# A change to a kernel

A Trainium2 kernel in raw Bass. Each change is traced through the code before it is run; then its result is given, and at the end why.

## The inputs

From the reference program:

~~~python
D_MODEL = 1024
BATCH = 1
SEQ = 1024
DEPTH = 1
N_MIXERS = 2
N_HYENA_LAYERS = (DEPTH + N_MIXERS - 1) // N_MIXERS
N_NA_LAYERS = DEPTH // N_MIXERS
GRID_W = 64
RMS_EPS = 1e-6
HY_SHORT_CONV = 3
HY_EMB_DIM = 33
HY_N_BANDS = (HY_EMB_DIM - 1) // 2
HY_FILTER_WIDTH = 64
HY_FAST_DECAY_PCT = 0.3
HY_SLOW_DECAY_PCT = 1.5
HY_DECAY_TARGET = 1e-2
NA_HEADS = 16
NA_HEAD_DIM = D_MODEL // NA_HEADS
NA_KH = 8
NA_KW = 16
FFN_HIDDEN = -(-8 * D_MODEL // (3 * 256)) * 256
CTX_LEN = 256
GLA_HEADS = 4
GLA_DK = 128
GLA_DV = 256
GLA_KW = GLA_HEADS * GLA_DK
GLA_VW = GLA_HEADS * GLA_DV
GATE_RANK = 16
GATE_NORM = 16.0
CHUNK = 64
ROPE_BASE = 10000.0
POOL_WINDOWS = (2, 4, 8, 16)
POOL_GROUPS = 4
POOL_W = D_MODEL
POOL_GW = POOL_W // POOL_GROUPS
EPS = 1e-6
IN_SPLITS = (GLA_KW, GLA_KW, GLA_VW, GLA_VW, GATE_RANK, GATE_RANK, POOL_W, POOL_W, D_MODEL, D_MODEL)
D_IN = 2 * GLA_KW + 2 * GLA_VW + 2 * GATE_RANK + 2 * POOL_W + 2 * D_MODEL
_drawn_inputs = setup_inputs
def setup_inputs(seed=0):
    out = dict(first_inputs(seed))
    for name, value in second_inputs(seed + 1).items():
        if name != "x":
            out[name + "_2"] = value
    return out
def setup_inputs(seed=0):
    import zlib
    import numpy as np
    out = dict(_drawn_inputs(seed))
    spreads = {}
    factors = {'norm_mix': 2.866,
     'norm_ffn': 10.955,
     'norm_final': 7.892,
     'hy_b_in': 3.208,
     'hy_conv_b': 3.071,
     'hy_f_b1': 8.0,
     'hy_f_b2': 8.0,
     'hy_f_b3': 8.0,
     'hy_f_freq': 8.0,
     'hy_decay': 3.054,
     'b_mod_2': 4.713,
     'hy_b_out': 8.0,
     'ctx_2': 3.375,
     'gla_norm_g_2': 5.334,
     'pool_scale_2': 5.01}
    for name, (base, spread) in spreads.items():
        noise = np.random.default_rng([zlib.crc32(name.encode()), seed]).standard_normal(out[name].shape)
        drawn = base * np.exp(spread * noise) if base else spread * noise
        out[name] = __import__('jax').numpy.asarray(drawn.astype(out[name].dtype))
    for name, factor in factors.items():
        out[name] = (out[name] * factor).astype(out[name].dtype)
    return out
~~~

## The kernel

This version passes the check below. Parts that the changes do not touch are left out, as marked.

~~~python
from contextlib import ExitStack
import numpy as np
import concourse.bass as bass
from concourse import mybir
F32 = mybir.dt.float32
F32R = mybir.dt.float32r
ACT = mybir.ActivationFunctionType
ALU = mybir.AluOpType
ds = bass.ds
P = 128
D = 1024
T = 1024
KT = D // P
# ... lines 14 to 24 left out
HALF = N1 // 2
GROUPS = 16
# ... lines 27 to 33 left out
VEC = {}
# ... lines 35 to 39 left out
    VEC[_n] = _c
    _c += _w
NVEC = _c
# ... lines 43 to 48 left out
NCST = _c
# ... lines 50 to 97 left out
J0, N0, A0 = {}, {}, {}
# ... lines 99 to 112 left out
    A0[_name] = _a
# ... lines 114 to 116 left out
        self.eng, self.sem, self.n, self.base = eng, sem, 0, 0
# ... lines 118 to 122 left out
    def link(self, ins):
        self.do(ins)
        self.wait()
# ... lines 126 to 130 left out
def program(nc, d, out):
    ctx = ExitStack()
    with ctx:
        base = -(-nc.sbuf_base // 64) * 64
        def at(name, shape, offset, dt=F32):
            return nc.alloc_sbuf_tensor_at(name, shape, dt, offset=offset)
        def sem(name):
            return ctx.enter_context(nc.semaphore(name))
        o_vec = base
        o_cst = o_vec + NVEC * 4 + 8
        o_small = o_cst + NCST * 4
# ... lines 142 to 144 left out
        RH = o_wl + 8192
        RA = RH + 65536
        RX = RA + 65536
        RT = RX + 32768
        assert o_small + 568 <= o_raw and RT + 18880 <= nc.sbuf_usable_end
        K = 1024
        vec = at("vec", [P, NVEC], o_vec)
# ... lines 152 to 156 left out
        nv, nr, nq = (at(f"n{x}", [P, 16], o_small + 352 + 64 * k) for k, x in enumerate("vrq"))
        nc_ = at("nctx", [P, 3, 2], o_small + 544)
        cv, cr, cq = (nc_[:, k, :] for k in range(3))
        gfm = at("gfm", [P, 8], o_small)
# ... lines 161 to 164 left out
        A = at("A", [P, 2, KT, T], RA, F32R)
        X = at("X", [P, KT, T], RX)
        TT = [at(f"T{i}", [P, T], RT + 4 * K * i) for i in range(4)]
        feat = at("feat", [66, T], RA + 32 * K)
        fa = at("fa", [P, T], RA + 36 * K)
        fu = at("fu", [P, T], RA + 40 * K)
        fh = at("fh", [P, T], RA + 44 * K)
        fw1 = at("fw1", [66, P], RA + 8 * K)
        fw2 = at("fw2", [P, P], RA + 8 * K + 512)
        fw3 = at("fw3", [P, P], RA + 9 * K)
        crep = at("crep", [P, 2 * D], RA + 56 * K)
        mw = [at(f"mw{m}", [P, D], RA + 24 * K + 4 * K * m) for m in range(2)]
# ... lines 177 to 180 left out
        tap = [at(f"tap{u}", [P, T], (RX + 12 * K, RX + 16 * K, RA + 48 * K, RA + 52 * K)[u]) for u in range(4)]
        gsp = [at(f"gsp{u}", [P, T], RX + 20 * K + 4 * K * u) for u in range(2)]
        gacc = at("gacc", [P, T], RX + 28 * K)
        dftx = at("dftx", [P, P], RT + 16896)
        tcol = at("tcol", [P, 2, 2, N2], RT + 17408)
# ... lines 186 to 191 stand in the diff
        tabs = [at(f"tabs{u}", [P, T], RA + 56 * K + 4 * K * u) for u in range(2)]
        sn = [at(f"sn{u}", [P, KT, 2, HALF], RX + 4 * K * u) for u in range(2)]
        st_ = [at(f"st{u}", [P, T], RX + 8 * K + 4 * K * u) for u in range(2)]
        sa = [at("sa0", [P, T], RX + 16 * K), at("sa1", [P, T], RT + 12352), gsp[0], gsp[1]]
        kf = [at(f"kf{u}", [P, 7, HALF], (RT + 16448, RT + 12352, RT + 14144, o_wl + 4096, o_wl + 5888)[u]) for u in range(5)]
# ... lines 197 to 200 left out
        yi = [at(f"yi{u}", [P, T], (o_wh, o_wl, o_raw)[u]) for u in range(3)]
        YB = at("YB", [P, N2, T], RH)
        CX = at("CX", [P, KT, TC], RA + 56 * K)
        cxacc = at("cxacc", [P, TC], RA + 31 * K)
        HC = [at("HCH", [P, KT, TC], RA + 24 * K, F32R), at("HCL", [P, KT, TC], RA + 56 * K, F32R)]
        QT = at("QT", [P, T], RA)
        KTt = at("KT", [P, T], RA + 4 * K)
        BB = [at("BF", [P, T], RA + 8 * K), at("BB", [P, T], RA + 12 * K)]
        QD = [at("QF", [P, T], RA + 16 * K), QT]
        KD = [at("KF", [P, T], RA + 20 * K), KTt]
        KDT = [at("KFT", [P, NCH, P], RA + 32 * K), at("KBT", [P, NCH, P], RA + 36 * K)]
        ROT = [at("ROTQ", [P, T], RA + 32 * K), at("ROTK", [P, T], RA + 36 * K)]
        KDTC = at("KDTC", [P, 2, NCC, P], RA + 40 * K)
        KC = at("KC", [P, TC], RA + 42 * K)
        BBC = at("BBC", [P, 2, TC], RA + 43 * K)
        KDC = at("KDC", [P, 2, TC], RA + 45 * K)
        COS = at("COS", [P, T], RA + 47 * K)
# ... lines 218 to 238 left out
        ps = [ctx.enter_context(nc.psum_tensor(f"ps{s}", [P, 2 * 512], F32)) for s in range(4)]
# ... lines 240 to 248 left out
        const_in, vec_in, feat_in, filt_in = (sem(f"{x}_in") for x in ("const", "vec", "feat", "filt"))
        x_in = [sem(f"x_in{k}") for k in range(4)]
        raw_in = [sem("raw_in0"), sem("raw_in1")]
        hi_made, split_made = sem("hi_made"), sem("split_made")
        panel_done, aux_done = sem("panel_done"), sem("aux_done")
        evac = [sem(f"evac{s}") for s in range(4)]
        act_chain, dve_chain = sem("act_chain"), sem("dve_chain")
        ended = {e: sem(f"ended_{e}") for e in ("pe", "act", "dve")}
        def slot(phase, u):
            return (J0[phase] + u) % 4
        def turn(phase, u, i=0, per=0):
            return (J0[phase] + u) // 4 + i * (per // 4)
# ... lines 261 to 279 left out
        class NormSems:
            def __init__(self, tag, chain=True, split=True, tiles=True):
                self.sq, self.acc, self.r, self.rb = (sem(f"{x}_{tag}") for x in ("sq", "acc", "r", "rb"))
                if chain:
                    self.var, self.r0 = sem(f"var_{tag}"), sem(f"r0_{tag}")
                if tiles:
                    self.h = sem(f"h_{tag}")
                if split:
                    self.hi, self.lo = sem(f"hi_{tag}"), sem(f"lo_{tag}")
# ... lines 289 to 294 stand in the diff
        c_made, s_made = sem("c_made"), sem("s_made")
        sn_made = sem("sn_made")
        s1_out = [sem("s1_out0"), sem("s1_out1")]
        silu_c = sem("silu_c")
        mod_in = [sem(f"mod_in{m}") for m in range(2)]
        crep_in = vec_in
        mod_used = sem("mod_used")
# ... lines 302 to 314 stand in the diff
            b = 64 * (g % 2) + 32 * (g // 8) + g // 2 % 4
            return slice(b, b + 29, 4)
        skip_made, y_made, y_hi, y_lo = sem("skip_made"), sem("y_made"), sem("y_hi"), sem("y_lo")
        xr_in = sem("xr_in")
# ... lines 319 to 340 left out
        def vcol(name, j=0):
            return vec[:, ds(VEC[name] + j, 1)]
# ... lines 343 to 356 left out
        def heads_pe(pe, h, free, panel_mm):
# ... lines 358 to 375 left out
            pe.wait_ge(split_made, h * HP + (n0 + 1))
            begin(3)
            panel_mm(p(3), n0 % 2, H, T, 8).then_inc(panel_done, 1)
            pe.wait_ge(split_made, h * HP + (n0 + 2))
            begin(4)
            panel_mm(p(4), (n0 + 1) % 2, H, T, 8).then_inc(aux_done, 1)
            begin(5)
            for parts in (((0, whi), (1, whi)), ((0, wlo),)):
# ... lines 384 to 387 left out
                last.then_inc(panel_done if parts[0][1] is wlo else key_hi_used, 1)
            def values(u, act, tiles, t0):
                begin(u)
                for pair in (((0, 2), (1, 3)) if tiles == 4 else ((0,), (1,))):
                    for parts in (((0, whi), (1, whi)), ((0, wlo),)):
                        if u == 8 and parts[0][1] is wlo:
                            pe.wait_ge(split_made, h * HP + (n0 + 4))
# ... lines 395 to 404 left out
            values(10, HC, 2, 0).then_inc(panel_done, 2)
# ... lines 406 to 470 left out
        def heads_act(act, h, ch):
# ... lines 472 to 543 left out
            for u, dr, chunks in STATE_JOBS:
                act.wait_ge(aux_done, aux_at(h, u - 4))
                for c in chunks:
                    i_ = A_(SR[dr][:, c + (1, -1)[dr], :], p(u)[:, (c % 4) * DV:(c % 4 + 1) * DV], ACT.Copy,
                            scale=col[dr][:, 30 + c:31 + c])
# ... lines 549 to 726 left out
        def _(sp):
# ... lines 728 to 735 left out
            for k in range(2):
                sp.dma_start(X[:, k, :], xv[:, k, :]).then_inc((cx_in, x_in[0])[k], 16)
            for k in range(1, 4):
                sp.dma_start(X[:, 2 * k:2 * k + 2, :], xv[:, 2 * k:2 * k + 2, :]).then_inc(x_in[k], 16)
            panel(1, 1)
            sp.dma_start(cst[:, :], d["cst"]).then_inc(const_in, 16)
            for t, n in ((fw2, "fw2"), (fw3, "fw3")):
                sp.dma_start(t[:, :], d[n]).then_inc(filt_in, 16)
            def panels(lo, hi):
                assert lo >= 2 and (hi - lo) % 2 == 0
                with sp.Fori(0, (hi - lo) // 2) as i:
                    for u in range(2):
                        n = lo + u + i * 2
                        sp.wait_ge(split_made, n - 1)
# ... lines 750 to 757 left out
            sp.wait_ge(n1.lo, KT)
            sp.wait_ge(n1.acc, KT + 2)
            sp.dma_start(wtap[:, :], d["wtap"]).then_inc(filt_in, 16)
            for c in range(2):
                for r in range(2):
                    sp.dma_start(dec[HALF * c:HALF * c + HALF, 512 * r:512 * r + 512],
                                 d["dec"][HALF * r:HALF * r + HALF, 512 * c:512 * c + 512]).then_inc(filt_in, 16)
                    sp.dma_start(tcol[HALF * c:HALF * c + HALF, r, :, :].rearrange("p a m -> p (a m)"),
                                 d["cst"][HALF * r:HALF * r + HALF, CST["tneg"]:CST["tneg"] + 2 * N2]).then_inc(filt_in, 16)
                sp.dma_start(dftx[HALF * c:HALF * c + HALF, :],
                             d["cst"][HALF * (1 - c):HALF * (1 - c) + HALF, CST["dft_g"]:CST["dft_g"] + P]
                             ).then_inc(filt_in, 16)
            panels(4, 6)
            sp.wait_ge(split_made, 5)
# ... lines 772 to 783 left out
            def filter_in(g):
                if g >= 3:
                    sp.wait_ge(spec_gm, g - 2)
                sp.dma_start(gr[g % 3][:, :], g1r[g * P:(g + 1) * P, :]).then_inc(gr_in[g % 3][0], 16)
# ... lines 788 to 795 left out
            for n in ZPANELS:
                sp.wait_ge(split_made, n + 2)
# ... lines 798 to 807 left out
            sp.wait_ge(split_made, N0["sfwd"] + 2)
            panel(N0["sfwd"] + 3, (N0["sfwd"] + 3) % 2)
            for m in range(N2):
# ... lines 811 to 813 left out
                if m % 2 and m < 8:
                    n = N0["sfwd"] + 4 + m // 2
                    sp.wait_ge(split_made, n - 1)
                    panel(n, n % 2)
                if m == 11:
                    for u in range(2):
                        sp.wait_ge(g1_out[u], 16 * (N2 // 2))
                    sp.wait_ge(aux_done, A0["sfwd"] + sfwd_aux("norm"))
                    filter_in(0)
                    sp.wait_ge(kc_made, 16 + GROUPS * 64)
                    matrices(0)
                    sp.wait_ge(split_made, N0["wout"])
# ... lines 826 to 831 left out
            sp.wait_ge(aux_done, A0["sfwd"] + sfwd_aux("dft", PAIRS - 1, 1))
# ... lines 833 to 835 left out
            sp.wait_ge(panel_done, N0["wout"])
            matrices(3)
            filter_in(3)
            for g in range(GROUPS - 3):
                signal_in(g + 3)
                if g + 4 < GROUPS:
                    matrices(g + 4)
# ... lines 843 to 848 stand in the diff
            sp.wait_ge(ended["act"], 1)
            sp.wait_ge(ended["dve"], 1)
            sp.dma_start(X[:, :, :], xv).then_inc(xr_in, 16)
            panels(N0["wout"] + 2, N0["second"] + 1)
            sp.wait_ge(panel_done, N0["wout"] + 8)
# ... lines 854 to 863 left out
            def mixed_panels(lo, hi):
                for n in range(lo, hi):
                    for f in loads.get(n, ()):
                        modp(f)
                    sp.wait_ge(split_made, n - 1)
# ... lines 869 to 872 left out
            sp.wait_ge(panel_done, N0["down0"] + 8)
# ... lines 874 to 878 left out
            sp.wait_ge(panel_done, N0["up2"])
# ... lines 880 to 882 left out
            sp.wait_ge(aux_done, A0["ztap"] + 2 * N2)
            sp.dma_start(wup_h[:, :], d["wup"][:, 0:DK]).then_inc(wup_in, 16)
            n = N0["lrx"]
            for q in range(2):
                sp.wait_ge(split_made, n + q - 1)
                panel(n + q, (n + q) % 2)
            sp.wait_ge(panel_done, n)
# ... lines 890 to 899 left out
            for u in range(HP):
                sp.wait_ge(split_made, n + u - 1)
                panel(n + u, (n + u) % 2)
                if u == 2:
                    sp.wait_ge(nf1.h, KT)
                    sp.dma_start(xsv, X[:, :, :]).then_inc(x_spilled, 16)
# ... lines 906 to 908 left out
            with sp.Fori(1, HEADS - 1) as h:
                for u in range(HP):
                    sp.wait_ge(split_made, h * HP + (n + u - 1))
# ... lines 912 to 916 left out
            sp.wait_ge(split_made, n - 1)
# ... lines 918 to 925 left out
        def _(pool):
# ... lines 927 to 929 left out
            nc.gpsimd.tensor_tensor(wlo[:, 0, :, :], wraw[:, 0, :, :], whi[:, 0, :, :].bitcast(F32), ALU.subtract
                                    ).then_inc(split_made, 1)
            pool.wait_ge(split_made, 2)
            def pair(i, quick=False):
                for s in range(2):
                    pool.wait_ge(raw_in[s], i * 16 + 16)
                    pool.wait_ge(panel_done, i * 2 + s - 1)
# ... lines 937 to 940 left out
                    nc.gpsimd.tensor_tensor(wlo[:, s, :, :], wraw[:, s, :, :], whi[:, s, :, :].bitcast(F32),
                                            ALU.subtract).then_inc(split_made, 1)
            def rest(pairs_lo, pairs_hi):
                with pool.Fori(pairs_lo, pairs_hi) as i:
                    pair(i)
# ... lines 946 to 952 stand in the diff
            rest(N0["wout"] // 2, V_PANEL // 2)
            with pool.Fori(0, HEADS) as h:
                for q in range(HP // 2):
                    pair(h * (HP // 2) + (V_PANEL // 2 + q), quick=(q == 0))
            rest(V_PANEL // 2 + HEADS * HP // 2, NSPLIT // 2)
            if NSPLIT % 2:
                n = NSPLIT - 1
                pool.wait_ge(raw_in[0], (n // 2 + 1) * 16)
                pool.wait_ge(panel_done, n - 1)
                nc.gpsimd.tensor_copy(whi[:, 0, :, :], wraw[:, 0, :, :]).then_inc(hi_made, 1)
                pool.wait_ge(hi_made, n + 1)
                nc.gpsimd.tensor_tensor(wlo[:, 0, :, :], wraw[:, 0, :, :], whi[:, 0, :, :].bitcast(F32), ALU.subtract
                                        ).then_inc(split_made, 1)
        @block.tensor
        def _(pe):
            mm = nc.tensor.matmul
            def free(phase, u, i=0, per=0):
                q = turn(phase, u, i, per)
                if not (isinstance(q, int) and q == 0):
                    pe.wait_ge(evac[slot(phase, u)], q)
            def panel_mm(p, ws, act, width, nk, ready=None, order=range(KT), part=range(KT)):
                last = None
                step = min(512, width)
                for q, k in enumerate(order[:nk]):
                    if q not in part:
                        continue
                    if ready is not None:
                        pe.wait_ge(ready[0], ready[1] + q + 1)
                    for w, a in ((whi, 0), (whi, 1), (wlo, 0)):
                        for c in range(width // step):
                            last = mm(p[:, c * step:(c + 1) * step], w[:, ws, k, :],
                                      operand(act, a, k, c * step, step),
start=(q == 0 and w is whi and a == 0), stop=(q == nk - 1 and w is wlo))
                return last
            def panel_jobs(phase, trips, act, nk=8, ready=None, per=4, order=range(KT)):
                n0 = N0[phase]
                with pe.Fori(0, trips) as i:
                    for u in range(per):
                        pe.wait_ge(split_made, i * per + (n0 + u + 1))
                        free(phase, u, i, per)
                        panel_mm(ps[slot(phase, u)], (n0 + u) % 2, act, T, nk, ready, order).then_inc(panel_done, 1)
# ... lines 994 to 1009 left out
            def mlp(phase, u, w, src, ready):
                free(phase, u)
                pe.wait_ge(*ready)
# ... lines 1013 to 1017 left out
            def project(phase, u, ready=None, part=range(KT)):
                n = N0[phase] + u
                if part[0] == 0:
                    pe.wait_ge(split_made, n + 1)
                    free(phase, u)
                last = panel_mm(ps[slot(phase, u)], n % 2, H, T, 8, ready, part=part)
                if part[-1] == KT - 1:
                    last.then_inc(panel_done, 1)
# ... lines 1026 to 1032 left out
            pe.wait_ge(filt_in, 208)
# ... lines 1034 to 1101 left out
            for kind, *j in SFWD:
                if kind == "panel":
                    n = N0["sfwd"] + j[0]
                    o = sfwd_job("panel", j[0])
                    pe.wait_ge(split_made, n + 1)
                    free("sfwd", o)
                    panel_mm(ps[slot("sfwd", o)], n % 2, H, T, 8).then_inc(panel_done, 1)
# ... lines 1109 to 1126 left out
            def filter_spectra(g):
                pe.wait_ge(*landed(kf_in, g))
                pe.wait_ge(*landed(gr_in, g))
# ... lines 1130 to 1156 left out
            for g in range(GROUPS):
# ... lines 1158 to 1160 left out
                if g + 1 < GROUPS:
                    filter_spectra(g + 1)
            inverse(GROUPS - 1)
            pe.drain().then_inc(ended["pe"], 1)
            pe.wait_ge(const_in, 96)
            pe.wait_ge(spec_ev, GROUPS)
            for g in range(GROUPS - 3, GROUPS):
                pe.wait_ge(*y_stored(g))
            for o, (kind, *j) in enumerate(INV):
                p = ps[slot("inv", o)]
# ... lines 1171 to 1176 stand in the diff
                                      YB[:, m0 + 2 * u + h, c0:c0 + w], start=True, stop=True)
                else:
                    e, q = j[0], inv_rows(j[0])
                    pe.wait_ge(evac[slot("inv", q)], turn("inv", q) + 1)
# ... lines 1181 to 1187 stand in the diff
            norm_spread("norm2", n2, nr)
            for u in range(1, 3):
                project("second", u)
            f0 = 0
            for p, nf in enumerate(FPARTS):
                for u, (up_, trips) in enumerate(UPS[p]):
                    panel_jobs(up_, trips, H)
                    if len(UPS[p]) > 1:
                        if u == 0:
                            norm_sums("normc", (cxacc, ncx, KT + 2), width=TC)
                        else:
                            free("normcb", 0)
                            norm_spread("normcb", ncx, cr, TC)
                panel_jobs(f"down{p}", 2, A, nk=nf, ready=(ff_lo, f0))
                f0 += nf
            norm_sums("normf", (TT[2], nf1, KT + 1), (TT[3], n3, KT + 1))
            pe.wait_ge(split_made, N0["lrx"] + 1)
            free("lr", 0)
            ws = N0["lrx"] % 2
            pe.wait_ge(ncx.lo, KT)
            panel_mm(ps[slot("lr", 0)], ws, HC, TC, 8).then_inc(aux_done, 1)
            free("norm3", 0)
            norm_spread("norm3", n3, nr[:, 8:16])
            norm_spread("normf", nf1, nr[:, 0:8])
            free("lrx", 0)
            panel_mm(ps[slot("lrx", 0)], ws, H, T, 8, (n3.lo, 0)).then_inc(panel_done, 1)
# ... lines 1214 to 1218 left out
            for g in range(4):
                for u in range(4):
                    n = N0["pool"] + 4 * g + u
                    pe.wait_ge(split_made, n + 1)
                    free("pool", 6 * g + u)
                    panel_mm(ps[slot("pool", 6 * g + u)], n % 2, H, T, 8).then_inc(panel_done, 1)
# ... lines 1225 to 1234 left out
            panel_jobs("gb", 2, H)
            panel_jobs("mixb", 2, A, ready=(pb_lo, 0))
            panel_jobs("wout2", 2, H, ready=(m_lo, 0))
            norm_sums("norm4", (TT[2], n4, KT + 2))
            norm_spread("norm4", n4, nr)
        @block.scalar
        def _(act):
            A_ = nc.scalar.activation
            ch = Steps(act, act_chain)
            def square(n, src, k, ring=TT):
                act.wait_ge(n.acc, k + 1)
                A_(ring[k % 2][:, :], src, ACT.Square).then_inc(n.sq, 1)
            def rsqrt(n, w=8, v=nv, r=nr):
                act.wait_ge(n.var, 1)
                ch.link(A_(r[:, 0:w], v[:, 0:w], ACT.Ln))
                A_(r[:, 0:w], r[:, 0:w], ACT.Exp, scale=-0.5).then_inc(n.r0, 1)
            def norm_hi(n, hi, shift, ring=TT):
                for k in range(KT):
                    act.wait_ge(n.h, k + 1)
                    A_(hi(k), ring[k % 2][:, :], ACT.Identity, bias=shift(k)).then_inc(n.hi, 1)
            def h_hi(k):
                return H[:, 0, k, :]
            def gained_hi(n, src, dst, gain):
                A_(dst, src, ACT.Copy, scale=gain).then_inc(n.hi, 1)
            act.wait_ge(vec_in, 16)
            A_(nr[:, 0:1], vcol("norm_mix"), ACT.Copy, scale=vcol("norm_mix"))
            for k in range(KT):
                act.wait_ge(x_in[k // 2] if k else cx_in, 16)
                gained_hi(n1, X[:, k, :], H[:, 0, k, :], vcol("norm_mix", k))
# ... lines 1264 to 1270 stand in the diff
                act.wait_ge(arg_made, l + 1)
# ... lines 1272 to 1283 stand in the diff
            act.wait_ge(filt_in, 208)
# ... lines 1285 to 1293 stand in the diff
                if m >= 4:
                    act.wait_ge(aux_done, A0["ztap"] + ztap_aux("spread", m - 4))
                    act.wait_ge(tabs_made, m - 3)
                for r in range(2):
                    i_ = A_(tap[m % 4][:, r * 512:(r + 1) * 512], dec[:, r * 512:(r + 1) * 512], ACT.Exp,
                            scale=tcol[:, r, 0, m:m + 1], bias=tcol[:, r, 1, m:m + 1])
# ... lines 1300 to 1306 left out
            for n in ZPANELS:
                o = ztap_job("panel", n)
                middle(evac[slot("ztap", o)], turn("ztap", o) + 1, n, (ca, cb_)[n % 2], n // 2 + 8 + 8 * (n % 2))
# ... lines 1310 to 1314 left out
                for m in tap_spreads_of(n):
                    if m % 2:
                        o = ztap_job("spread", m)
                        act.wait_ge(aux_done, A0["ztap"] + ztap_aux("spread", m))
                        if m >= 2:
                            act.wait_ge(g1_out[1], 16 * (m // 2))
                        A_(gsp[1][:, :], ps[slot("ztap", o)][:, :], ACT.Copy).then_inc(evac[slot("ztap", o)], 1)
# ... lines 1322 to 1330 left out
            act.wait_ge(aux_done, A0["ztap"] + 2 * N2)
# ... lines 1332 to 1334 left out
            for kind, *j in SFWD:
                if kind == "panel":
                    due = j[0]
                elif kind == "turn":
                    i, o = j[0], sfwd_job("turn", j[0])
                    act.wait_ge(aux_done, A0["sfwd"] + sfwd_aux("turn", i))
                    A_(st_[i % 2][:, :], ps[slot("sfwd", o)][:, :], ACT.Copy).then_inc(evac[slot("sfwd", o)], 1)
# ... lines 1342 to 1347 left out
            def filter_out(g):
# ... lines 1349 to 1351 left out
                A_(gq[g % 2][:, :], ps[G_SLOT][:, :], ACT.Copy).then_inc(spec_g, 1)
            def result_out(g):
                act.wait_ge(spec_inv, g + 1)
                if g >= 3:
                    act.wait_ge(*y_stored(g - 3))
                A_(yi[g % 3][:, :], ps[Y_SLOT][:, :], ACT.Copy).then_inc(spec_ev, 1)
# ... lines 1358 to 1367 left out
            def y_hi_of(e):
                act.wait_ge(y_made, e + 1)
                A_(A[:, 0, e, :], TT[2 + e % 2][:, :], ACT.Copy).then_inc(y_hi, 1)
            def skip_of(e):
# ... lines 1372 to 1374 left out
                A_(TT[e % 2][:, :], S[:, e, :], ACT.Copy, scale=vcol("skip", e)).then_inc(skip_made, 1)
# ... lines 1376 to 1382 left out
            for o, (kind, *j) in enumerate(INV):
                if kind == "rows":
                    c0, w, m0 = j
                    act.wait_ge(aux_done, A0["inv"] + o + 1)
                    A_(YB[:, m0 // 2:m0 // 2 + T // w, c0:c0 + w], ps[slot("inv", o)][:, :].rearrange("p (a b) -> p a b", b=w),
                       ACT.Copy).then_inc(evac[slot("inv", o)], 1)
# ... lines 1389 to 1393 left out
            def residual_squares(ph, n, src, gain=None):
                with act.Fori(0, 2) as i:
                    for u in range(4):
                        e = i * 4 + u
                        x = src[:, ds(e, 1), :].rearrange("p a t -> p (a t)")
                        act.wait_ge(evac[slot(ph, u)], turn(ph, u, i, 4) + 1)
# ... lines 1400 to 1487 left out
            with act.Fori(0, 2) as i:
                for u in range(4):
                    e = i * 4 + u
                    act.wait_ge(ma_made, e + 1)
                    act.dma_start(mad[ds(e, 1), :, :].rearrange("k p t -> (k p) t"),
                                  X[:, ds(e, 1), :].rearrange("p a t -> p (a t)")).then_inc(ma_out, 16)
            act.wait_ge(pool_pad, 1)
            for g in range(4):
                if g:
                    act.wait_ge(aux_done, A0["pool"] + 2 * g)
                act.dma_start(wpl[:, :, :], d["wpool"][g].rearrange("p (k m) -> p k m", k=2)).then_inc(pool_in, 16)
                act.dma_start(icnt[:, :], d["icnt"][g]).then_inc(pool_in, 16)
                for u in range(2):
                    s = slot("pool", 6 * g + u)
                    act.wait_ge(panel_done, N0["pool"] + 4 * g + u + 1)
                    A_(up[u][:, PAD:PAD + T], ps[s][:, :], ACT.Copy).then_inc(evac[s], 1)
                for m in range(2):
                    s = slot("pool", 6 * g + 2 + m)
                    act.wait_ge(panel_done, N0["pool"] + 4 * g + 2 + m + 1)
                    A_(TT[m][:, :], ps[s][:, :], ACT.Silu).then_inc(evac[s], 1)
                for m in range(2):
                    act.wait_ge(evac[slot("pool", 6 * g + 4 + m)], turn("pool", 6 * g + 4 + m) + 1)
                    A_(A[:, 0, 2 * g + m, :], TT[2 + m][:, :], ACT.Copy).then_inc(pb_hi, 1)
            with act.Fori(0, 2) as i:
                for u in range(4):
                    e = i * 4 + u
                    act.wait_ge(panel_done, e + (N0["gb"] + 1))
# ... lines 1515 to 1519 left out
            def merged_hi(e, u):
                act.wait_ge(mb_made, e + 1)
                steady(act)
                A_(H[:, 0, ds(e, 1), :].rearrange("p a t -> p (a t)"), TT[u][:, :], ACT.Copy).then_inc(m_hi, 1)
# ... lines 1524 to 1542 left out
        def _(dve):
# ... lines 1544 to 1558 left out
            def norm_variance(n, phase, v):
                dve.wait_ge(aux_done, A0[phase] + 1)
                V_.tensor_scalar(v, ps[slot(phase, 0)][:, 0:v.shape[1]], 1.0 / D, EPS, ALU.mult, ALU.add
                                 ).then_inc(n.var, 1)
            def norm_rstd(n, phase, v, r, q):
                norm_variance(n, phase, v)
                newton(n, v, r, q)
            def norm_tiles(n, phase, src, gain, hi=None, lo=None, shift=None, ring=TT, width=T):
                r = ps[slot(phase, 0)][:, 0:width]
# ... lines 1568 to 1580 left out
                dve.sem_inc(evac[slot(phase, 0)], 1)
# ... lines 1582 to 1584 left out
                return H[:, 0, k, :]
            def h_lo(k):
                return H[:, 1, k, :]
            def x_tile(k):
                return X[:, k, :]
# ... lines 1590 to 1600 stand in the diff
            def argument_rest(l):
                for cst_ in (C1, C2, C3):
                    ch.link(V_.scalar_tensor_tensor(out=fa[:, :], in0=fu[:, :], scalar=-cst_, in1=fa[:, :],
                                                    op0=ALU.mult, op1=ALU.add))
                V_.tensor_scalar(fu[:, :], fa[:, :], PI_LOW, -PI_LOW, ALU.min, ALU.max).then_inc(arg_made, 1)
# ... lines 1606 to 1609 left out
            sum_start(n1, TT[2][:, :])
            dve.wait_ge(vec_in, 16)
            def v24(name):
                return vec[:, VEC[name]:VEC[name] + 24]
            t24 = TT[3][:, 0:24]
            ch.link(V_.tensor_tensor(t24, v24("cw0"), v24("cw1"), ALU.add))
            ch.link(V_.tensor_tensor(t24, t24, v24("cw2"), ALU.add))
# ... lines 1617 to 1622 stand in the diff
            dve.wait_ge(split_made, 1)
            V_.tensor_tensor(wlo[:, 1, :, :], wraw[:, 1, :, :], whi[:, 1, :, :].bitcast(F32), ALU.subtract
# ... lines 1625 to 1662 stand in the diff
                dve.wait_ge(aux_done, A0["ztap"] + ztap_aux("value", m))
                dve.wait_ge(decay_made, m + 1)
                V_.tensor_tensor(tap[m % 4][:, :], ps[slot("ztap", o)][:, :], tap[m % 4][:, :], ALU.mult
                                 ).then_inc(evac[slot("ztap", o)], 1)
            def tap_added(m):
# ... lines 1668 to 1670 left out
            for n in ZPANELS:
                o = ztap_job("panel", n)
                z_tile(ps[slot("ztap", o)], evac[slot("ztap", o)], turn("ztap", o) + 1, n, n // 2 + 8 + 8 * (n % 2))
                for m in tap_values_of(n):
                    tap_made(m)
                s_conv(n, n // 2, n % 2)
                for m in tap_values_of(n):
                    tap_added(m)
                for m in tap_spreads_of(n):
                    if m % 2 == 0:
                        o = ztap_job("spread", m)
                        dve.wait_ge(aux_done, A0["ztap"] + ztap_aux("spread", m))
# ... lines 1683 to 1685 left out
            def x0_conv(f):
                conv(f + 16, f, ca[:, :], G0[:, f, :])
            def signal_rows(i):
                for u in range(2):
                    m, o = 2 * i + u, sfwd_job("dft", i, u)
                    dve.wait_ge(aux_done, A0["sfwd"] + sfwd_aux("dft", i, u))
# ... lines 1692 to 1696 left out
            for kind, *j in SFWD:
# ... lines 1698 to 1702 left out
                elif kind == "norm":
                    o = sfwd_job("norm")
                    dve.wait_ge(aux_done, A0["sfwd"] + sfwd_aux("norm"))
# ... lines 1706 to 1722 left out
            def y_lo_of(e):
                dve.wait_ge(y_hi, e + 1)
                V_.tensor_tensor(A[:, 1, e, :], TT[2 + e % 2][:, :], A[:, 0, e, :].bitcast(F32), ALU.subtract
                                 ).then_inc(y_lo, 1)
            for e in range(KT):
# ... lines 1728 to 1730 left out
                if e >= 2:
                    dve.wait_ge(y_lo, e - 1)
                dve.wait_ge(aux_done, A0["inv"] + o + 1)
# ... lines 1734 to 1742 left out
            dve.wait_ge(y_lo, KT)
            sum_start(n2, TT[2][:, :])
            dve.wait_ge(xr_in, 16)
            with dve.Fori(0, 2) as i:
                for u in range(4):
                    e = i * 4 + u
                    dve.wait_ge(panel_done, e + (N0["wout"] + 1))
                    x = X[:, ds(e, 1), :].rearrange("p a t -> p (a t)")
                    V_.scalar_tensor_tensor(out=x, in0=ps[slot("wout", u)][:, :], scalar=vcol("b_out", e), in1=x,
                                            op0=ALU.add, op1=ALU.add).then_inc(evac[slot("wout", u)], 1)
                    dve.wait_ge(evac[slot("wout", u)], turn("wout", u, i, 4) + 1)
# ... lines 1754 to 1758 left out
            def ff_dve(f, t, pg, pu, gs, gturn, us, uturn):
                dve.wait_ge(panel_done, pg)
                V_.tensor_tensor(TT[0][:, :], ps[gs][:, :], TT[3][:, :], ALU.mult).then_inc(evac[gs], 1)
                dve.wait_ge(panel_done, pu)
# ... lines 1763 to 1790 left out
            for p, nf in enumerate(FPARTS):
# ... lines 1792 to 1828 left out
                ph = f"down{p}"
# ... lines 1830 to 1883 left out
            for g, w in enumerate(POOL_WINDOWS):
                dve.wait_ge(pool_in, 32 * (g + 1))
                for u in range(2):
# ... lines 1887 to 1889 left out
                    while span < w:
                        width -= span
                        dst = (wa, wb)[q % 2]
# ... lines 1893 to 1935 left out
def _constants():
# ... lines 1937 to 1945 left out
    n1, k1 = np.arange(N1, dtype=f8)[:, None], np.arange(HALF, dtype=f8)[None, :]
# ... lines 1947 to 1963 left out
    cols = tok.reshape(2, HALF, N2).transpose(0, 2, 1).reshape(2, T)
# ... lines 1965 to 1994 left out
def _layout(x):
    g = {k: np.asarray(v) for k, v in x.items()}
    cols = lambda a: np.asarray(a).reshape(-1, P).T
    vec = np.zeros((P, NVEC), np.float32)
# ... lines 1999 to 2021 left out
    def add(w, f, rows=slice(None)):
# ... lines 2023 to 2083 left out
~~~

## The check

Each version is built for the chip and then run in the instruction-level simulator with its race detector on. The run must end, and the outputs must be finite and agree with the reference within bounds. A version can fail by a data race, a semaphore race, a deadlock, NaN or inf, wrong values, a read of memory that it has not written, or a refusal by the build. The simulator fills memory that was never written with NaN and refuses most reads of bytes that still belong to an earlier tile.

## Change 1, to the kernel above

~~~diff
--- before.py
+++ after.py
@@ -186,6 +186,8 @@
         S = at("S", [P, KT, T], RA)
         G0 = at("G0", [P, KT, T], RA + 32 * K)
         zp = at("zp", [P, T + 2], RT)
+        zq = at("zq", [P, T + 2], RA + 27 * K)
+        fbf = at("fbf", [P, 3], o_small + 224)
         R1 = at("R1", [P, T], RT + 4128)
         ca = at("ca", [P, T], RT + 8256)
         cb_ = at("cb_", [P, T], RT + 8256 + 4 * K)
@@ -289,6 +291,7 @@
         n1, n2 = NormSems("mix", tiles=False), NormSems("ffn", tiles=False)
         n3, ncx, n4 = NormSems("x2"), NormSems("ctx"), NormSems("fin2", split=False)
         nf1 = NormSems("fin", chain=False, split=False)
+        fbf_made = n3.var
         arg_made, sin_made, tabs_made, hb_made = sem("arg_made"), sem("sin_made"), sem("tabs_made"), sem("hb_made")
         decay_made, tap_sum = sem("decay_made"), sem("tap_sum")
         g1_out = [sem("g1_out0"), sem("g1_out1")]
@@ -302,13 +305,15 @@
         kc_made = x_in[0]
         spec_gm, spec_g, spec_xm, spec_y, spec_inv, spec_ev = (
             sem(f"spec_{x}") for x in ("gm", "g", "xm", "y", "inv", "ev"))
-        gr_in = [(sem(f"gr_in{u}"), 0) for u in range(3)]
+        gr_in = [(filt_in, 208), (sem("gr_in1"), 0), (sem("gr_in2"), 0)]
         bs_in = [(sem("bs_in"), 0), (s1_out[0], 16 * (N2 // 4)), (s1_out[1], 16 * (N2 // 4))]
         kf_in = [(x_in[1 + u], 16) for u in range(3)] + [(g1_out[u], 16 * (N2 // 2 + N2 // 4)) for u in range(2)]
         def landed(ring, g):
             s, b = ring[g % len(ring)]
             return s, b + 16 * (g // len(ring) + 1)
         y_out = [sem(f"y_out{u}") for u in range(3)]
+        y_late = sem("y_late")
+        Y_HALVES = range(GROUPS - 2, GROUPS)
         def y_stored(g):
             return y_out[g % 3], 16 * (g // 3 + 1)
         def y_rows(g):
@@ -843,6 +848,7 @@
                     filter_in(g + 4)
             n = N0["wout"]
             sp.wait_ge(*y_stored(GROUPS - 2))
+            sp.wait_ge(y_late, 16 * len(Y_HALVES))
             panel(n, n % 2)
             panel(n + 1, (n + 1) % 2)
             sp.wait_ge(ended["pe"], 1)
@@ -946,7 +952,11 @@
             rest(1, N0["wout"] // 2)
             for g in range(GROUPS):
                 pool.wait_ge(spec_ev, g + 1)
-                pool.dma_start(YB[y_rows(g), :, :], yi[g % 3][:, :]).then_inc(y_stored(g)[0], 16)
+                cols = slice(0, T // 2 if g in Y_HALVES else T)
+                pool.dma_start(YB[y_rows(g), :, cols], yi[g % 3][:, cols]).then_inc(y_stored(g)[0], 16)
+            for g in Y_HALVES:
+                pool.dma_start(YB[y_rows(g), :, T // 2:T], yi[g % 3][:, T // 2:T]).then_inc(y_late, 16)
+            pool.wait_ge(y_late, 16 * len(Y_HALVES))
             for g in range(GROUPS - 3, GROUPS):
                 pool.wait_ge(*y_stored(g))
             pool.wait_ge(spec_inv, GROUPS)
@@ -1171,6 +1181,8 @@
                 free("inv", o)
                 if kind == "rows":
                     c0, w, m0 = j
+                    if c0 >= T // 2:
+                        pe.wait_ge(y_late, 16 * len(Y_HALVES))
                     for u in range(T // w):
                         for h in range(2):
                             last = mm(p[HALF * h:HALF * h + HALF, u * w:(u + 1) * w], cc("idft"),
@@ -1181,7 +1193,19 @@
                     for m in range(PAIRS):
                         last = nc.tensor.transpose(p[:, m * P:(m + 1) * P], YB[:, m, e * P:(e + 1) * P], ident)
                 last.then_inc(aux_done, 1)
-            panel_jobs("wout", 2, A, ready=(y_lo, 0))
+            def output(u, part=range(KT)):
+                n = N0["wout"] + u
+                if part[0] == 0:
+                    pe.wait_ge(split_made, n + 1)
+                    free("wout", u)
+                last = panel_mm(ps[slot("wout", u)], n % 2, A, T, 8, (y_lo, 0), part=part)
+                if part[-1] == KT - 1:
+                    last.then_inc(panel_done, 1)
+            for part in (range(KT - 3), range(KT - 3, KT - 2), range(KT - 2, KT - 1), range(KT - 1, KT)):
+                for u in range(2):
+                    output(u, part)
+            for u in range(2, 8):
+                output(u)
             project("first", 0, (n2.lo, 0))
             norm_sums("norm2", (TT[2], n2, KT + 2))
             project("second", 0)
@@ -1264,7 +1288,13 @@
             act.wait_ge(raw_in[1], 16)
             act.wait_ge(hi_made, 1)
             A_(whi[:, 1, :, :], wraw[:, 1, :, :], ACT.Copy).then_inc(hi_made, 1)
-            for k in range(KT):
+            for k in range(2):
+                square(n1, X[:, k, :], k)
+            act.wait_ge(fbf_made, 1)
+            act.wait_ge(aux_done, A0["mlp0"] + 1)
+            A_(fa[:, :], ps[slot("mlp0", 0)][:, :], ACT.Identity, scale=vcol("f_freq"), bias=fbf[:, 0:1]
+               ).then_inc(evac[slot("mlp0", 0)], 1)
+            for k in range(2, KT):
                 square(n1, X[:, k, :], k)
             rsqrt(n1)
             def sine(l):
@@ -1272,12 +1302,17 @@
                 if l:
                     act.wait_ge(aux_done, A0["mlp1"] + 1)
                 A_(fh[:, :], fu[:, :], ACT.Sin).then_inc(sin_made, 1)
-            def middle(done, count, n, t, f):
+            def middle(done, count, n, t, f, row=zp):
                 act.wait_ge(done, count)
                 steady(act)
-                A_(t[:, :], zp[:, 1:T + 1], ACT.Identity, scale=vcol("cw1", f), bias=vcol("cb", f)).then_inc(c_made, 1)
+                A_(t[:, :], row[:, 1:T + 1], ACT.Identity, scale=vcol("cw1", f), bias=vcol("cb", f)).then_inc(c_made, 1)
             def first_z(phase, n, f):
-                middle(evac[slot(phase, 0)], turn(phase, 0) + 1, n, (ca, cb_)[n % 2], f)
+                middle(evac[slot(phase, 0)], turn(phase, 0) + 1, n, (ca, cb_)[n % 2], f, (zp, zq)[n % 2])
+            def filter_layer(l):
+                s = slot(f"mlp{l}", 0)
+                act.wait_ge(aux_done, A0[f"mlp{l}"] + 1)
+                act.wait_ge(arg_made, l)
+                A_(fa[:, :], ps[s][:, :], ACT.Identity, scale=vcol("f_freq"), bias=fbf[:, l:l + 1]).then_inc(evac[s], 1)
             sine(0)
             act.wait_ge(n1.rb, 1)
             A_(R1[:, :], ps[slot("norm1", 0)][:, :], ACT.Copy).then_inc(evac[slot("norm1", 0)], 1)
@@ -1285,9 +1320,11 @@
             ch.link(A_(dec[:, :], dec[:, :], ACT.Abs))
             first_z("zin0", 0, 8)
             first_z("zin1", 1, 16)
+            filter_layer(1)
             sine(1)
             first_z("zin2", 2, 9)
             first_z("zin3", 3, 17)
+            filter_layer(2)
             act.wait_ge(arg_made, 3)
             A_(hb[:, :, :].rearrange("p a b -> p (a b)"), fu[:, :], ACT.Sin).then_inc(hb_made, 1)
             def decays(m):
@@ -1590,11 +1627,8 @@
             def argument_turns(l):
                 phase, u = f"mlp{l}", 0
                 s = slot(phase, u)
-                dve.wait_ge(aux_done, A0[phase] + 1)
                 if l:
                     dve.wait_ge(sin_made, l)
-                V_.tensor_scalar(fa[:, :], ps[s][:, :], vcol(f"f_b{l + 1}"), vcol("f_freq"), ALU.add, ALU.mult
-                                 ).then_inc(evac[s], 1)
                 dve.wait_ge(evac[s], turn(phase, u) + 1)
                 ch.link(V_.tensor_scalar(fu[:, :], fa[:, :], 1.0 / (2 * np.pi), MAGIC, ALU.mult, ALU.add))
                 ch.link(V_.tensor_scalar(fu[:, :], fu[:, :], MAGIC, None, ALU.subtract))
@@ -1617,6 +1651,8 @@
             ch.link(V_.tensor_tensor(t24, t24, v24("b_in"), ALU.mult))
             ch.link(V_.tensor_tensor(v24("cb"), v24("cb"), t24, ALU.add))
             ch.link(V_.tensor_scalar(v24("b_in"), v24("b_in"), -1.0, None, ALU.mult))
+            V_.tensor_scalar(fbf[:, :], vec[:, VEC["f_b1"]:VEC["f_b1"] + 3], vcol("f_freq"), None, ALU.mult
+                             ).then_inc(fbf_made, 1)
             for k in range(KT):
                 gained_lo(n1, k, X[:, k, :], H[:, 1, k, :], H[:, 0, k, :], vcol("norm_mix", k))
             dve.wait_ge(hi_made, 2)
@@ -1625,38 +1661,41 @@
                              ).then_inc(split_made, 1)
             for k in range(KT):
                 add_square(n1, k, TT[2][:, :], TT[k % 2][:, :])
+            norm_variance(n1, "norm1", nv[:, 0:8])
             argument_turns(0)
-            norm_variance(n1, "norm1", nv[:, 0:8])
             argument_rest(0)
             newton(n1, nv[:, 0:8], nr[:, 0:8], nq[:, 0:8])
             dve.wait_ge(const_in, 16)
             dve.wait_ge(evac[slot("norm1", 0)], turn("norm1", 0) + 1)
-            def z_tile(p, done, count, n, f):
+            def z_tile(p, done, count, n, f, zp=zp):
                 dve.wait_ge(panel_done, n + 1)
                 V_.tensor_scalar(zp[:, 0:T + 2:T + 1], ones[:, 0:2], vcol("b_in", f), None, ALU.mult)
                 V_.tensor_tensor(zp[:, 1:T + 1], p[:, :], R1[:, :], ALU.mult).then_inc(done, 1)
                 dve.wait_ge(done, count)
-            def conv(n, f, t, dst):
+            def conv(n, f, t, dst, zp=zp):
                 dve.wait_ge(c_made, n + 1)
                 ch.link(V_.scalar_tensor_tensor(out=t, in0=zp[:, 0:T], scalar=vcol("cw0", f), in1=t,
                                                 op0=ALU.mult, op1=ALU.add))
                 ch.link(V_.scalar_tensor_tensor(out=dst, in0=zp[:, 2:T + 2], scalar=vcol("cw2", f), in1=t,
                                                 op0=ALU.mult, op1=ALU.add))
-            def s_conv(n, e, h):
+            def s_conv(n, e, h, zp=zp):
                 t = (ca, cb_)[h]
-                conv(n, e + (8 + 8 * h), t[:, :], t[:, :])
+                conv(n, e + (8 + 8 * h), t[:, :], t[:, :], zp)
                 if h:
                     V_.tensor_tensor(S[:, ds(e, 1), :].rearrange("p a t -> p (a t)"), ca[:, :], cb_[:, :],
                                      ALU.mult).then_inc(s_made, 1)
                     dve.wait_ge(s_made, e + 1)
-            for n in range(4):
+            def first_z(n):
                 ph = f"zin{n}"
                 s = slot(ph, 0)
-                z_tile(ps[s], evac[s], turn(ph, 0) + 1, n, n // 2 + 8 + 8 * (n % 2))
-                if n % 2:
-                    argument_turns(n // 2 + 1)
-                    argument_rest(n // 2 + 1)
-                s_conv(n, n // 2, n % 2)
+                z_tile(ps[s], evac[s], turn(ph, 0) + 1, n, n // 2 + 8 + 8 * (n % 2), (zp, zq)[n % 2])
+            for i in range(2):
+                first_z(2 * i)
+                first_z(2 * i + 1)
+                for h in range(2):
+                    s_conv(2 * i + h, i, h, (zp, zq)[h])
+                argument_turns(i + 1)
+                argument_rest(i + 1)
             ch.link(V_.memset(gacc[:, :], 0.0))
             def tap_made(m):
                 o = ztap_job("value", m)
~~~

### Trace

1. The diff in order.
   - Two buffers are added: `zq` at RA+27K (4104 bytes) and `fbf` at o_small+224 (12 bytes).
   - `fbf_made` becomes another name for `n3.var`.
   - `gr_in[0]` becomes `(filt_in, 208)`. `y_late` and `Y_HALVES` = 14, 15 are new.
   - SP waits for `y_late` 32 before the wout panels.
   - Pool stores columns 0:512 of groups 14 and 15 on `y_out`, then columns 512:1024 on `y_late`.
   - PE waits for `y_late` when `c0 >= T // 2`.
   - The wout loop is unrolled, with u = 0, 1 interleaved over k parts 0..4, 5, 6, 7.
   - ScalarE takes over the filter's frequency scaling out of the mlp slots, with bias `fbf`. The mlp0 one sits after squares 0 and 1.
   - `middle` and `first_z` take a row buffer, `zp` or `zq`.
   - VectorE drops its `aux_done` wait and `tensor_scalar` in `argument_turns`, makes `fbf`, moves `norm_variance` ahead, and runs the first z tiles in pairs.

2. `zq` covers RA+27K to RA+31K+8. While n = 0..3 run, S rows 0 and 1 are written, at RA+0 to RA+8K. `fw1`, `fw2` and `fw3` lie at 8K to 9.5K and `feat` starts at 32K. The S rows at 24K to 32K come with e = 6, 7, written later by VectorE, the same engine that last reads `zq`. `mw` overlaps, but its early loads, if any, are in unprinted lines. Both edge columns are written by `zp[:, 0:T + 2:T + 1]` under the parameter name, and columns 1..T by the multiply, so every column of `zq` has a writer before `conv` reads it. `fbf` at +224..236 lies below `nv` at +352; its other neighbours are unprinted.

3. Is the `filt_in` base right? Printed increments are fw2 and fw3 = 32, wtap = 16, then for each c two pairs of DMAs and one dftx, 5 × 2 × 16 = 160. The total is 208. `filter_in(0)` comes after `g1_out` and `aux_done` waits, which follow PE's own `pe.wait_ge(filt_in, 208)`. Group 0 lands at 224, group 15 at 208 + 96 = 304. `filter_in` increments `gr_in[g % 3][0]`, and `landed` adds the base. The count holds.

4. The late stores. Group 14 uses `yi[2]` at o_raw, group 15 `yi[0]` at o_wh. Two DMAs add 32 to `y_late`, and every waiter asks for the full 32, so the Trainium skill's DMA page warning about intermediate counts does not bite. Overwriting o_raw by `panel(n, ...)` is held by SP's new wait. Overwriting o_wh is held by Pool's. ScalarE refills `yi[g % 3]` for g ≤ 15 only after `y_stored(12)` or earlier, none of which is a half store. Destination [8, 16, 512] and source [128, 512] have matching element order.

5. Could PE read late columns early? Rows jobs with c0 < 512 touch c0:c0+w; INV's widths are unprinted, but a width dividing 512 from an aligned c0 stays below 512. Others wait for `y_late`. The evacuations write the same columns the job read. Transposes for e wait on the rows job's evacuation.

6. The wout loop. u = 0 waits `split_made` N0+1 and a free slot, and runs k 0..4; u = 1 does likewise in the next slot; then k = 5, 6, 7 alternate. Start is set only at q = 0, and the two groups sit in different slots, hence different banks, so neither clears the other's bits. Does u = 1's earlier wait starve? Pool splits panel N0+1 once `panel_done` reaches N0, before u = 0 finishes. Its slot is freed by evacuations of inverse jobs already issued. u = 0 gives `panel_done` N0+1 and u = 1 N0+2, the order VectorE expects. For u = 2..7, `turn` gives (J0+u)//4, the same count as the loop form. No stall here.

7. ScalarE's mlp0 read: it waits for `fbf_made` 1, then `aux_done`. VectorE makes `fbf` before `gained_lo`, and ScalarE's `gained_hi` instructions stand earlier, so there is no circle. Squares 2..7 now wait for mlp0. If PE ran norm1 before mlp0 that would lock. The old VectorE order took mlp0 before norm1, which suggests mlp0 comes first, but PE's line is unprinted. `argument_turns` still waits for `evac` before reading `fa`.

8. Layers 1 and 2. `filter_layer(1)` waits for `arg_made` 1 and stands after `sine(0)` in the code; `fa`'s last VectorE reader is the op incrementing `arg_made`. `filter_layer(2)` waits for `arg_made` 2. VectorE reaches `argument_turns(1)` after z tiles 0 and 1 and both convs; ScalarE issues `first_z` 0, 1 before `filter_layer(1)`. The orders agree. Algebra: (x + b)·f = f·x + b·f, with `fbf` = b·f over three columns from `f_b1`, provided the three are adjacent in `vec` (layout unprinted).

9. Now the alias `fbf_made = n3.var`. Who else counts on `n3.var`? `n3 = NormSems("x2")` keeps `chain=True`, so it has `var` and `r0`, while `nf1` has `chain=False` and neither. PE sums both in one phase: `norm_sums("normf", (TT[2], nf1, KT + 1), (TT[3], n3, KT + 1))`, and spreads read `nr[:, 8:16]` and `nr[:, 0:8]`. One chain must therefore make the sixteen rstd columns, and only n3 of this pair can carry it. The printed helper `norm_variance` ends `.then_inc(n.var, 1)`. The chain's consumer is `rsqrt`, with the literal `act.wait_ge(n.var, 1)` followed by `Ln` of `v[:, 0:w]`.

10. Run the values. At the start VectorE's `fbf` instruction takes `n3.var` to 1. Much later the variance of the x2 and final norms takes it to 2. `rsqrt` for n3 asks for 1, which has been true since the start. ScalarE may then read `nv` before VectorE writes it. The diff raises neither this threshold nor adds a base, unlike `kc_made`, whose wait is `16 + GROUPS * 64`. ScalarE and VectorE are separate streams ordered only by semaphores. ScalarE's preceding squares order nothing about PE's sums or the variance write. The call itself is in unprinted lines, so this rests on the printed helpers and on nf1 lacking the chain.

11. Weighing. Stores, wout parts, `filt_in` and `zq` close on printed lines, but for INV's widths and `mw`'s early loads. PE's mlp0 order and the neighbours of `fbf` stay unseen. The alias makes n3's `rsqrt` wait already satisfied, leaving VectorE's write of `nv` and ScalarE's read unordered. It would be a data race on SBUF, with wrong scales behind it; the race detector should meet it before the values are compared. The forecast is a data race.

Verdict before the run: it fails with a data race (chance of passing: 24 in 100).

### Result

The version read memory that it had not written, or went out of bounds.

~~~text
RuntimeError: Attempt to read data for sbuf tensor nv_55 (id: 12) accessed memory that's partially uninitialized
~~~

## Trying a fix

Step 10 found this: `n3.var` already holds 1 from `fbf`, so n3's `rsqrt` likely runs `Ln` over `nv` before its second eight columns are written, hence "partially uninitialized". The wait must count both increments; raising only n3's threshold keeps the alias.

~~~diff
--- before.py
+++ after.py
@@ -1270,5 +1270,5 @@
                 A_(ring[k % 2][:, :], src, ACT.Square).then_inc(n.sq, 1)
             def rsqrt(n, w=8, v=nv, r=nr):
-                act.wait_ge(n.var, 1)
+                act.wait_ge(n.var, 2 if n is n3 else 1)
                 ch.link(A_(r[:, 0:w], v[:, 0:w], ACT.Ln))
                 A_(r[:, 0:w], r[:, 0:w], ACT.Exp, scale=-0.5).then_inc(n.r0, 1)
~~~

With 2 asked of n3, `Ln` follows both the `fbf` increment and the later variance write, both from VectorE; the other norms keep 1. No semaphore or memory is added. A deadlock would follow if n3's variance did not increment exactly once, and a direct waiter on `n3.var` may hide in left-out lines. ScalarE had probably come as far as the late norm, so most earlier waits closed; wrong values or a later race remain possible. Chance of passing: 84 in 100.

The patched version passed the check.

The run confirms that a threshold of 2 for n3 is enough for the check, though the patched version was not run on a chip. The patch cures the fault: the wait again covers the variance write. It gives up no part of the change. That n3's norm goes through `rsqrt`, and that its variance increments once, were readings of left-out lines; the pass agrees with both. The forecast's deadlock would need a variance that never incremented `n3.var`: a second increment from it would not block a wait for 2.

## Why change 1 failed

The rule comes from the code: a wait for a count asks how many increments came, not which instruction made them. Before the change n3's variance write was the only instruction that raised `n3.var`, so 1 was enough. A chip would be harmed as well. The Trainium skill's architecture page says engines synchronise only through semaphores, so ScalarE could take stale or arbitrary bytes as variances and scale rows wrongly (not run).

The trace in hindsight. Steps 9 and 10 reached the cause. Step 11 went wrong with "the race detector should meet it before the values are compared". It ranked only a race against wrong values and never asked whether the bytes read early had ever been written.

The printed code pointed there. `nv` has 16 columns, every printed call that names its columns names `nv[:, 0:8]`, and step 9 itself spoke of "the sixteen rstd columns". The check can refuse a read of unwritten bytes on its own. Step 10 stopped at "ScalarE may then read `nv` before VectorE writes it" without splitting the columns into stale and never written.

Step 10 also named two ways out, a raised threshold or a base. The patched version took the first and passed.

To carry over. When a change gives an existing semaphore another increment that can come before those its waits were written for, recheck every wait on it, whether its threshold is literal or computed. Then list which bytes the released reader touches and whether any of them has had a writer by that time, since an early read of bytes that nothing has written can be reported as an uninitialized read instead of a race.
